# Earlier normalisation/transposition of the input groups ahead of the first w_in column, with an explicit wait for the HGRN lower bounds

A Trainium2 kernel in Tile, reviewed for correctness before it was run.

## The reference

~~~python
import jax, jax.numpy as jnp
from jax import lax
import numpy as np
D_MODEL = 2048
BATCH = 1
SEQ = 256
DEPTH = 1
PLE_DIM = 256
ATTN_HEADS = 16
ATTN_KV_HEADS = 4
ATTN_HEAD_DIM = 64
ATTN_GROUP = ATTN_HEADS // ATTN_KV_HEADS
ATTN_Q_WIDTH = ATTN_HEADS * ATTN_HEAD_DIM
ATTN_KV_WIDTH = ATTN_KV_HEADS * ATTN_HEAD_DIM
WINDOW = 128
ATTN_BLOCK = 128
ROPE_THETA = 10000.0
HGRN_WIDTH = D_MODEL // 2
HGRN_EXPAND = 128
HGRN_HEADS = HGRN_WIDTH // HGRN_EXPAND
HGRN_DK = HGRN_EXPAND
HGRN_DV = HGRN_WIDTH // HGRN_HEADS
HGRN_CHUNK = 64
D_FF = ((8 * D_MODEL + 3 * 256 - 1) // (3 * 256)) * 256
RMS_EPS = 1e-6
IN_SIZES = (ATTN_Q_WIDTH, ATTN_KV_WIDTH, ATTN_KV_WIDTH,
            HGRN_HEADS * HGRN_DK, HGRN_HEADS * HGRN_DK, HGRN_HEADS * HGRN_DV, HGRN_HEADS * HGRN_DV,
            D_MODEL, D_MODEL)
IN_WIDTH = sum(IN_SIZES)
kernel_name = "hybrid_swa_sink_hgrn2_gated_block"
def rms_norm(x, gain):
    xf = x.astype(jnp.float32)
    y = xf * lax.rsqrt(jnp.mean(xf * xf, axis=-1, keepdims=True) + RMS_EPS)
    return (y * gain.astype(jnp.float32)).astype(x.dtype)
def rotary(t, positions):
    half = t.shape[-1] // 2
    inv_freq = ROPE_THETA ** (-jnp.arange(half, dtype=jnp.float32) / half)
    ang = positions.astype(jnp.float32)[..., None] * inv_freq
    cos = jnp.cos(ang)[:, :, None, :]
    sin = jnp.sin(ang)[:, :, None, :]
    t1 = t[..., :half].astype(jnp.float32)
    t2 = t[..., half:].astype(jnp.float32)
    return jnp.concatenate([t1 * cos - t2 * sin, t2 * cos + t1 * sin], axis=-1).astype(t.dtype)
def sliding_window_attention(q, k, v, sinks):
    B, S, _, D = q.shape
    nb = S // ATTN_BLOCK
    qb = q.reshape(B, nb, ATTN_BLOCK, ATTN_KV_HEADS, ATTN_GROUP, D)
    def band(t):
        tp = jnp.pad(t, ((0, 0), (ATTN_BLOCK, 0), (0, 0), (0, 0)))
        tb = tp.reshape(B, nb + 1, ATTN_BLOCK, ATTN_KV_HEADS, D)
        return jnp.concatenate([tb[:, :-1], tb[:, 1:]], axis=2)
    kb, vb = band(k), band(v)
    scores = jnp.einsum('bnqhgd,bnkhd->bnhgqk', qb, kb,
                        preferred_element_type=jnp.float32) * (D ** -0.5)
    qi = jnp.arange(ATTN_BLOCK)[:, None] + ATTN_BLOCK
    ki = jnp.arange(2 * ATTN_BLOCK)[None, :]
    local = (ki <= qi) & (qi - ki < WINDOW)
    not_pad = (jnp.arange(nb) > 0)[:, None, None] | (ki >= ATTN_BLOCK)[None]
    valid = local[None] & not_pad
    scores = jnp.where(valid[None, :, None, None], scores, -jnp.inf)
    sink = jnp.broadcast_to(
        sinks.astype(jnp.float32).reshape(1, 1, ATTN_KV_HEADS, ATTN_GROUP, 1, 1),
        scores.shape[:-1] + (1,))
    probs = jax.nn.softmax(jnp.concatenate([scores, sink], axis=-1), axis=-1)[..., :-1]
    out = jnp.einsum('bnhgqk,bnkhd->bnqhgd', probs.astype(v.dtype), vb)
    return out.reshape(B, S, ATTN_HEADS * D)
def hgrn2_recurrence(q, f_logit, i, lb):
    B, S = q.shape[0], q.shape[1]
    nc = S // HGRN_CHUNK
    lb = lb.astype(jnp.float32)
    z = f_logit.astype(jnp.float32)
    log_f = jnp.log(lb + (1.0 - lb) * jax.nn.sigmoid(z))
    k = (1.0 - lb) * jax.nn.sigmoid(-z)
    qf = jax.nn.silu(q.astype(jnp.float32)) * (HGRN_DK ** -0.5)
    vf = i.astype(jnp.float32)
    def to_chunks(t):
        return t.reshape(B, nc, HGRN_CHUNK, HGRN_HEADS, t.shape[-1]).transpose(1, 0, 3, 2, 4)
    qc, kc, vc = to_chunks(qf), to_chunks(k), to_chunks(vf)
    bc = jnp.cumsum(to_chunks(log_f), axis=3)
    causal = jnp.tril(jnp.ones((HGRN_CHUNK, HGRN_CHUNK), dtype=bool))
    def step(state, inp):
        q_c, k_c, v_c, b_c = inp
        b_last = b_c[:, :, -1:, :]
        o_inter = jnp.einsum('bhtk,bhkv->bhtv', q_c * jnp.exp(b_c), state)
        diff = b_c[:, :, :, None, :] - b_c[:, :, None, :, :]
        decay = jnp.exp(jnp.where(causal[:, :, None], diff, -jnp.inf))
        scores = jnp.einsum('bhtk,bhsk,bhtsk->bhts', q_c, k_c, decay)
        o_intra = jnp.einsum('bhts,bhsv->bhtv', scores, v_c)
        new_state = (jnp.exp(b_last[:, :, 0, :])[..., None] * state
                     + jnp.einsum('bhsk,bhsv->bhkv', k_c * jnp.exp(b_last - b_c), v_c))
        return new_state, o_inter + o_intra
    state0 = jnp.zeros((B, HGRN_HEADS, HGRN_DK, HGRN_DV), jnp.float32)
    _, o = lax.scan(step, state0, (qc, kc, vc, bc))
    return o.transpose(1, 0, 3, 2, 4).reshape(B, S, HGRN_HEADS, HGRN_DV).astype(q.dtype)
def setup_inputs(seed: int = 0) -> dict:
    key = jax.random.key(seed)
    ks = jax.random.split(key, 20)
    def dense(k, fan_in, fan_out):
        return jax.random.normal(k, (DEPTH, fan_in, fan_out), jnp.float32) * fan_in ** -0.5
    def gain(k, n):
        return 1.0 + 0.02 * jax.random.normal(k, (DEPTH, n), jnp.float32)
    return {
        "x": jax.random.normal(ks[0], (BATCH, SEQ, D_MODEL), jnp.float32),
        "p": jax.random.normal(ks[1], (DEPTH, BATCH, SEQ, PLE_DIM), jnp.float32),
        "positions": jnp.broadcast_to(jnp.arange(SEQ, dtype=jnp.int32), (BATCH, SEQ)),
        "g_mix_pre": gain(ks[2], D_MODEL),
        "w_in": dense(ks[3], D_MODEL, IN_WIDTH),
        "attn_sinks": jax.random.normal(ks[4], (DEPTH, ATTN_HEADS), jnp.float32),
        "hgrn_lb_logits": 0.5 * jax.random.normal(ks[5], (DEPTH + 1, HGRN_HEADS * HGRN_DK), jnp.float32),
        "hgrn_gnorm": gain(ks[6], HGRN_DV),
        "w_attn_branch": dense(ks[7], ATTN_Q_WIDTH, D_MODEL),
        "w_hgrn_branch": dense(ks[8], HGRN_HEADS * HGRN_DV, D_MODEL),
        "w_out": dense(ks[9], D_MODEL, D_MODEL),
        "g_mix_post": gain(ks[10], D_MODEL),
        "g_ffn_pre": gain(ks[11], D_MODEL),
        "w_gate_up": dense(ks[12], D_MODEL, 2 * D_FF),
        "w_down": dense(ks[13], D_FF, D_MODEL),
        "g_ffn_post": gain(ks[14], D_MODEL),
        "g_ple_pre": gain(ks[15], D_MODEL),
        "w_ple_gate": dense(ks[16], D_MODEL, D_MODEL),
        "w_ple_proj": dense(ks[17], PLE_DIM, D_MODEL),
        "g_ple_post": gain(ks[18], D_MODEL),
    }
def reference(x, p, positions, g_mix_pre, w_in, attn_sinks, hgrn_lb_logits, hgrn_gnorm,
              w_attn_branch, w_hgrn_branch, w_out, g_mix_post, g_ffn_pre, w_gate_up, w_down,
              g_ffn_post, g_ple_pre, w_ple_gate, w_ple_proj, g_ple_post):
    B, S, _ = x.shape
    split_at = np.cumsum(IN_SIZES)[:-1].tolist()
    lb_all = jnp.cumsum(jax.nn.softmax(hgrn_lb_logits.astype(jnp.float32), axis=0), axis=0)
    for layer in range(DEPTH):
        h = rms_norm(x, g_mix_pre[layer])
        proj = h @ w_in[layer]
        aq, ak, av, hq, hf, hi, hg, gate_a, gate_b = jnp.split(proj, split_at, axis=-1)
        aq = rotary(aq.reshape(B, S, ATTN_HEADS, ATTN_HEAD_DIM), positions)
        ak = rotary(ak.reshape(B, S, ATTN_KV_HEADS, ATTN_HEAD_DIM), positions)
        av = av.reshape(B, S, ATTN_KV_HEADS, ATTN_HEAD_DIM)
        y_attn = sliding_window_attention(aq, ak, av, attn_sinks[layer])
        o = hgrn2_recurrence(hq.reshape(B, S, HGRN_HEADS, HGRN_DK),
                             hf.reshape(B, S, HGRN_HEADS, HGRN_DK),
                             hi.reshape(B, S, HGRN_HEADS, HGRN_DV),
                             lb_all[layer].reshape(HGRN_HEADS, HGRN_DK))
        o = rms_norm(o, hgrn_gnorm[layer]) * jax.nn.silu(hg.reshape(B, S, HGRN_HEADS, HGRN_DV))
        y_hgrn = o.reshape(B, S, HGRN_HEADS * HGRN_DV)
        merged = (jax.nn.sigmoid(gate_a) * (y_attn @ w_attn_branch[layer])
                  + jax.nn.sigmoid(gate_b) * (y_hgrn @ w_hgrn_branch[layer]))
        x = x + rms_norm(merged @ w_out[layer], g_mix_post[layer])
        h = rms_norm(x, g_ffn_pre[layer])
        gate, up = jnp.split(h @ w_gate_up[layer], 2, axis=-1)
        x = x + rms_norm((jax.nn.silu(gate) * up) @ w_down[layer], g_ffn_post[layer])
        ple_gate = jax.nn.sigmoid(rms_norm(x, g_ple_pre[layer]) @ w_ple_gate[layer])
        e = (p[layer].astype(x.dtype) @ w_ple_proj[layer]) * ple_gate
        x = x + rms_norm(e, g_ple_post[layer])
    return x
_drawn_inputs = setup_inputs
def setup_inputs(seed=0):
    import zlib
    import numpy as np
    out = dict(_drawn_inputs(seed))
    spreads = {}
    factors = {'attn_sinks': 3.072,
     'hgrn_gnorm': 3.813,
     'g_mix_post': 3.904,
     'g_ffn_pre': 3.956,
     'g_ffn_post': 18.174,
     'g_ple_pre': 31.549,
     'g_ple_post': 25.215}
    for name, (base, spread) in spreads.items():
        noise = np.random.default_rng([zlib.crc32(name.encode()), seed]).standard_normal(out[name].shape)
        drawn = base * np.exp(spread * noise) if base else spread * noise
        out[name] = __import__('jax').numpy.asarray(drawn.astype(out[name].dtype))
    for name, factor in factors.items():
        out[name] = (out[name] * factor).astype(out[name].dtype)
    return out
~~~

## The kernel before

This version passed the check below.

Parts that the change does not touch are left out, as marked.

~~~python
import heapq
import math
from functools import partial
from collections import deque
from contextlib import ExitStack
import numpy as np
import concourse.bass as bass
import concourse.tile as tile
from concourse import mybir
from concourse._compat import with_exitstack
F32 = mybir.dt.float32
F32R = mybir.dt.float32r
I32 = mybir.dt.int32
AF = mybir.ActivationFunctionType
ALU = mybir.AluOpType
AX = mybir.AxisListType
P = 128
D = 2048
NB = 512
DFF = 5632
NJ = DFF // NB
NS = 59
EPS = 1e-6
NEG = -1.0e30
RND = 12582912.0
TABLES = (AF.Sigmoid, AF.Silu, AF.Exp, AF.Ln, AF.Sin)
TABLE_LOAD = 1.3
SPLIT, LOADED, PACE = 7, 5, 2.3
EXTRA = 6
LAG = 6
WIDE, SMALL = 0.227, 0.11
LATENCY = 0.2
MIXER = [5, 3, 7, 2, 6, 4, 8, 0, 11, 15, 1, 12, 9, 10, 16, 13, 17, 14, 18]
KGROUPS = [(0, 1), (2, 3), (4, 5), (6, 7), (8, 9, 10)]
# ... lines 35 to 59 left out
def block_kernel(ctx: ExitStack, tc: tile.TileContext, I, out: bass.AP):
    nc = tc.nc
    cst = ctx.enter_context(tc.tile_pool(name="cst", bufs=1))
    slots = ctx.enter_context(tc.tile_pool(name="slots", bufs=1))
    wraw = ctx.enter_context(tc.tile_pool(name="wraw", bufs=LOADED))
    wsplit = ctx.enter_context(tc.tile_pool(name="wsplit", bufs=SPLIT + 1))
    psum = ctx.enter_context(tc.tile_pool(name="psum", bufs=1, space=bass.MemoryType.PSUM))
# ... lines 67 to 70 left out
    class InOrder:
        def __init__(self, engine, us, per):
            self.engine, self.us, self.per, self.until, self.table = engine, us, per, 0.0, None
        def estimate(self, name, o, a, kw):
# ... lines 75 to 77 left out
            table = next((x for x in a if x in TABLES), None)
            us = self.us + self.per * n + (TABLE_LOAD if table not in (None, self.table) else 0.0)
            self.table = table or self.table
            outs = [x for x in (o, kw.get("accum_out")) if x is not None]
            ins = [x for x in (*a, *kw.values()) if hasattr(x, "shape")]
            start = max([clock[0], self.until] + [written.get(key(x), 0.0) for x in outs + ins])
# ... lines 84 to 93 left out
    V = InOrder(nc.vector, 0.08, 0.00105)
    A = InOrder(nc.scalar, 0.16, 0.00095)
    G, T, S = InOrder(nc.gpsimd, 0.6, 0.002), InOrder(nc.tensor, 0.0, 0.0), InOrder(nc.sync, 0.0, 0.0)
# ... lines 97 to 105 left out
    def step(gen):
        to = next(gen, None)
        if to is not None:
            if to is T:
                due = clock[0] + 0.2 + LATENCY
# ... lines 111 to 120 left out
    def pump():
        while waiting and waiting[0][0] <= clock[0]:
            step(heapq.heappop(waiting)[2])
    def hurry(done):
        while not done():
            step(heapq.heappop(waiting)[2])
    def nm(s):
# ... lines 128 to 130 left out
    def slot(s, shape=(P, NB), dt=F32):
        i = free_slots.popleft()
        t = slots.tile(list(shape), dt, tag=f"s{i}", name=nm(s))
        owner[id(t)] = i, t
        return t
    def free(*tiles):
        for t in tiles:
            free_slots.append(owner.pop(id(t))[0])
    def small(s, n=1):
        return cst.tile([P, n], F32, tag=nm(s), name=nm(s))
    banks, bank_of = deque(range(8)), {}
    def bank(s):
        i = banks.popleft()
        t = psum.tile([P, NB], F32, tag=f"b{i}", name=nm(s))
        bank_of[id(t)] = i, t
        return t
    def drop(ps):
        banks.append(bank_of.pop(id(ps))[0])
    def acc():
        hurry(lambda: banks)
        return bank("acc")
    def misc():
        while len(banks) < 3:
            yield 0.3
        return bank("misc")
# ... lines 156 to 173 left out
    in_pool, calm = deque(), [False]
    def load_pair():
        w, k, col = plan.pop()
        raw = wraw.tile([P, 2, NB], F32, tag="raw", name=nm("raw"))
        S.dma_start(raw, D2[w][k * P:(k + 2) * P, col:col + NB].rearrange("(c p) n -> p c n", p=P))
        loaded.append((w, k, col, raw))
    def split_pair():
        w, k, col, raw = loaded.popleft()
        if len(in_pool) < SPLIT + 1:
            hi = wsplit.tile([P, 2, NB], F32R, tag="wh", name=nm("wh"))
            lo = wsplit.tile([P, 2, NB], F32R, tag="wl", name=nm("wl"))
            act(hi, raw, AF.Copy)
            tt(lo, raw, hi.bitcast(F32), ALU.subtract)
            parts, done = [(hi[:, j, :], lo[:, j, :]) for j in range(2)], in_pool.popleft
            in_pool.append(k)
        else:
            parts = [(slot("wh", dt=F32R), slot("wl", dt=F32R)) for j in range(2)]
            for j in range(2):
                act(parts[j][0], raw[:, j, :], AF.Copy)
            for j in range(2):
                tt(parts[j][1], raw[:, j, :], parts[j][0].bitcast(F32), ALU.subtract)
            done = partial(free, *parts[0], *parts[1])
        ready.append(((w, k, col), parts, done))
    def prefetch():
        while loaded and (len(ready) < 2 or (
                not calm[0] and len(ready) + held[0] < depth[0] and clock[0] > paced[0])):
            paced[0] = max(paced[0], clock[0] - PACE) + PACE
            split_pair()
            if plan:
                load_pair()
    def terms(ps, lhs, k, parts, start, stop):
        xh, xl = lhs(k)
        wh, wl = parts
        mm(ps, xh, wh, t=WIDE, start=start, stop=False)
        mm(ps, xl, wh, t=WIDE, start=False, stop=False)
        mm(ps, xh, wl, t=WIDE, start=False, stop=stop)
    def stream(pss, lhs, w, ks, col, start=True, stop=True, lag=0, evac=None, last=False):
        n = len(ks) // 2
        pairs = {}
        def use(c, i):
            k = ks[2 * i]
            for j in range(2):
                terms(pss[c], lhs[c], k + j, pairs[i][0][j], start and i == 0 and j == 0,
                      stop and i == n - 1 and j == 1)
                if j == 0:
                    pump()
            if evac and i == n - 1:
                evac(c, pss[c])
        for i in range(n + lag):
            if lag and i in (lag, n):
                calm[0] = i == n and last
            if i < n:
                what, *pairs[i] = ready.popleft()
                assert what == (w, ks[2 * i], col), (what, w, ks[2 * i], col)
                held[0] += 1
                use(0, i)
                prefetch()
                pump()
            if i >= lag:
                use(1, i - lag)
                pairs[i - lag][1]()
                held[0] -= 1
                prefetch()
                pump()
    def block(w, ks, col, lhs, evac, lag=0, last=False):
        stream([acc(), acc()], lhs, w, ks, col, lag=lag, evac=evac, last=last)
    def lookup(groups):
        def there(g):
            return g in groups if isinstance(groups, dict) else len(groups) > g and groups[g] is not None
        def f(k):
            hurry(lambda: there(k // 4))
            hi, lo = groups[k // 4]
            return hi[:, k % 4, :], lo[:, k % 4, :]
        f.groups = groups
        return f
    def free_groups(groups):
        for pair in groups:
            free(*pair)
    junk = cst.tile([P, NB], mybir.dt.bfloat16, name="junk")
    table_row = cst.tile([1, 8], F32, name="table_row")
    def table(f):
        act(table_row, mhalf[:1], f)
    def square_sum(o, src, n=NB):
        act(junk[:, :n], src, AF.Square, accum_out=o)
    def transpose4(src):
        ps = yield from misc()
        for i in range(4):
            transpose(ps[:, cols(i)], src[:, cols(i)], ident)
        return ps
    def split(src, to, at):
        hi = slot("hi", (P, 4, P), F32R)
        lo = slot("lo", (P, 4, P), F32R)
        hf = hi.rearrange("p c t -> p (c t)")
        act(hf, src, AF.Copy)
        yield A
        tt(lo.rearrange("p c t -> p (c t)"), src, hf.bitcast(F32), ALU.subtract)
        to[at] = hi, lo
    def rstd(ss, n, width, m=1):
        t = ss
        if n > 1:
            t = small("ms", m)
            V.tensor_reduce(t, ss[:, :n], AX.X, ALU.add)
        u = small("mse", m)
        ts(u, t[:, :m], 1.0 / width, ALU.mult, EPS, ALU.add)
        r = small("rstd", m)
        G.tensor_tensor(r, u, mhalf[:, :m], ALU.pow)
        return r
    class Normed:
        def __init__(self, gcol0):
            self.gcol0, self.groups, self.ss, self.squared, self.r = gcol0, [None] * 4, small("ss", 4), 0, None
        def square(self, g, xt):
            self.squared += 1
            square_sum(self.ss[:, g:g + 1], xt)
        def hi(self, g, ps):
            c0 = self.gcol0 + 4 * g
            gain = [gcol[:, c0 + i:c0 + i + 1] for i in range(4)]
            hi = slot("hi", (P, 4, P), F32R)
            for i in range(4):
                act(hi[:, i, :], ps[:, cols(i)], AF.Copy, scale=gain[i])
            def lo():
                t = slot("lo", (P, 4, P), F32R)
                for i in range(4):
                    stt(t[:, i, :], ps[:, cols(i)], gain[i], hi[:, i, :].bitcast(F32), ALU.mult, ALU.subtract)
                drop(ps)
                self.groups[g] = hi, t
            return lo
        def add(self, g, xt):
            ps = yield from transpose4(xt)
            yield T
            lo = self.hi(g, ps)
            yield A
            lo()
        def ready(self):
            while self.r is None or clock[0] < self.due:
                yield 0.3
        def done(self):
            hurry(lambda: self.squared == 4)
            return rstd(self.ss, 4, D)
    x2 = I["x"].rearrange("o (c p) d -> (o c) p d", p=P)
    dram = ctx.enter_context(tc.tile_pool(name="dram", bufs=1, space=bass.MemoryType.DRAM))
    def load_x(c, g):
        t = slot("x")
        S.dma_start(t, x2[c, :, g * NB:(g + 1) * NB])
        return t
    ident = cst.tile([P, P], F32, name="ident")
    S.dma_start(ident, I["c_ident"])
    p2 = I["p"].rearrange("l o (c p) d -> p (l o c) d", p=P)
    pin = slot("pin")
    S.dma_start(pin.rearrange("p (c d) -> p c d", c=2), p2)
    xin = [[], []]
    for n, then_x in ((1, 1), (2, 1), (2, 2)):
        for _ in range(n):
            load_pair()
        for _ in range(then_x):
            for c in range(2):
                xin[c].append(load_x(c, len(xin[c])))
    gcol = cst.tile([P, 64], F32, name="gcol")
    mhalf = cst.tile([P, 8], F32, name="mhalf")
    V.memset(mhalf, -0.5)
    ones = cst.tile([P, P], F32, name="ones")
    V.memset(ones, 1.0)
    def gain_columns(names, at):
        row = slot("grow")
        n = 0
        for name in names:
            src = I[name].rearrange("o (c p) -> (o c) p", p=P)
            (A if at == 0 else G).dma_start(row[n:n + src.shape[0], :P], src)
            n += src.shape[0]
        if at:
            yield 10.0
        else:
            act(mhalf[:, 7:8], mhalf[:, 0:1], AF.Copy)
        ps = yield from misc()
        transpose(ps[:, :n], row[:n, :P], ident[:n, :n])
        V.tensor_copy(gcol[:, at:at + n], ps[:, :n])
        drop(ps)
        free(row)
    chain(gain_columns(["g_mix_pre"], 0))
    pT = {}
    def transpose_p():
        ps = yield from transpose4(pin)
        yield from split(ps, pT, 0)
        drop(ps)
        free(pin)
    chain(transpose_p())
    hurry(lambda: 0 in pT)
    lrow = slot("lrow")
    G.dma_start(lrow[:8, :256].rearrange("p (l d) -> p l d", d=P),
                I["hgrn_lb_logits"].rearrange("l (c p) -> c l p", p=P))
    ctri = slot("ctri")
    G.dma_start(ctri[:, :288], I["c_tri"])
    tri, stri, invf = ctri[:, 0:P], ctri[:, P:2 * P], ctri[:, 256:288]
    cmask = slot("cmask")
    G.dma_start(cmask[:, :320], I["c_lmask"])
    amask = slot("amask")
    G.dma_start(amask[:, :256], I["c_amask"])
    sinks = amask[:, 256:272]
    G.dma_start(sinks, I["attn_sinks"].rearrange("o h -> (o h)").partition_broadcast(P))
    posi = cst.tile([P, 2], I32, name="posi")
    G.dma_start(posi, I["positions"].rearrange("o (c p) -> p (o c)", p=P))
    lbs, oml = [slot("lb"), slot("lb")], [slot("oml"), slot("oml")]
    def lower_bounds():
        l0, l1, lm = lrow[:8, 0:P], lrow[:8, P:256], lrow[:8, 256:384]
        tt(lm, l0, l1, ALU.max)
        tt(l0, l0, lm, ALU.subtract)
        tt(l1, l1, lm, ALU.subtract)
        yield V
        act(lrow[:8, 0:256], lrow[:8, 0:256], AF.Exp)
        yield A
        tt(lm, l0, l1, ALU.add)
        V.reciprocal(lm, lm)
        tt(l0, l0, lm, ALU.mult)
        yield V
        lbd = dram.tile([8, P], F32, name="lbd")
        G.dma_start(lbd, l0)
        for g in range(2):
            G.dma_start(lbs[g], lbd[4 * g:4 * g + 4, :].rearrange("c p -> (c p)").partition_broadcast(P))
        free(lrow)
        yield 12.0
        for g in range(2):
            ts(oml[g], lbs[g], -1.0, ALU.mult, 1.0, ALU.add)
    K16 = list(range(16))
    projd = [[dram.tile([P, NB], F32, name=nm("projd")) for _ in range(4)] for _ in range(2)]
    norms = [Normed(0), Normed(0)]
    def p_lookup(c):
        return lambda k: (pT[0][0][:, 2 * c + k, :], pT[0][1][:, 2 * c + k, :])
    def add_xg(g):
        for c in range(2):
            chain(norms[c].add(g, xin[c][g]))
    def squares_x():
        for g in range(4):
            for c in range(2):
                yield A
                norms[c].square(g, xin[c][g])
                free(xin[c][g])
    def ev_p(n):
        def f(c, ps):
            t = slot("proj")
            act(t, ps, AF.Copy) if c == 0 else V.tensor_copy(t, ps)
            drop(ps)
            G.dma_start(projd[c][n], t)
            free(t)
        return f
    prefetch()
    for n in range(4):
        stream([acc(), acc()], [p_lookup(0), p_lookup(1)], "w_ple_proj", [0, 1], n * NB, evac=ev_p(n))
        if n in (0, 2):
            add_xg(n // 2)
    free(*pT[0])
    hT = [lookup(n.groups) for n in norms]
    first = [acc(), acc()]
    for g in range(4):
        for h in range(2):
            stream(first, hT, "w_in", [4 * g + 2 * h, 4 * g + 2 * h + 1], 5 * NB, g + h == 0, g + h == 4)
            if g in (1, 2) and h == 0:
                add_xg(g + 1)
        if g == 0:
            chain(lower_bounds())
        if g == 2:
            chain(squares_x())
        depth[0] += 1
    r1 = [n.done() for n in norms]
    rope = [{}, {}]
    def rotary_tables():
        n = 64
        posf = small("posf", 2)
        V.tensor_copy(posf, posi)
        work = slot("rot")
        used = [0]
        def tmp():
            used[0] += n
            return work[:, used[0] - n:used[0]]
        def rint(o, a, s):
            ts(o, a, s, ALU.mult, RND, ALU.add)
            ts(o, o, RND, ALU.subtract)
        two_pi = 2.0 * math.pi
        def parts(v):
            hi = math.floor(v * 512.0) / 512.0
            return hi, v - hi
        m2a, m2b = parts(2.0 ** 20 % two_pi)
        m1a, m1b = parts(2.0 ** 10 % two_pi)
        pa, pb = parts(two_pi)
        ang = tmp()
        for c in range(2):
            ts(ang[:, 32 * c:32 * c + 32], invf, posf[:, c:c + 1], ALU.mult)
        k2, k1, s, q, u = (tmp() for _ in range(5))
        yield 1.0
        rint(k2, ang, 2.0 ** -20)
        stt(ang, k2, -2.0 ** 20, ang, ALU.mult, ALU.add)
        rint(k1, ang, 2.0 ** -10)
        stt(ang, k1, -2.0 ** 10, ang, ALU.mult, ALU.add)
        ts(s, k1, m1a, ALU.mult)
        stt(s, k2, m2a, s, ALU.mult, ALU.add)
        yield 1.0
        tt(q, s, ang, ALU.add)
        rint(q, q, 1.0 / two_pi)
        stt(s, q, -pa, s, ALU.mult, ALU.add)
        tt(s, s, ang, ALU.add)
        ts(u, k1, m1b, ALU.mult)
        stt(u, k2, m2b, u, ALU.mult, ALU.add)
        stt(u, q, -pb, u, ALU.mult, ALU.add)
        tt(s, s, u, ALU.add)
        yield 1.0
        rint(q, s, 1.0 / two_pi)
        stt(s, q, -pa, s, ALU.mult, ALU.add)
        stt(s, q, -pb, s, ALU.mult, ALU.add)
        yield 1.0
        stt(u, s, -1.0, s, ALU.mult, ALU.max)
        ts(k1, s, 0.0, ALU.is_ge, 2.0, ALU.mult)
        ts(k1, k1, -1.0, ALU.add)
        ts(k2, u, -1.0, ALU.mult, math.pi, ALU.add)
        tt(k2, k2, u, ALU.min)
        ts(u, u, -1.0, ALU.mult, math.pi / 2, ALU.add)
        yield V
        act(u, u, AF.Sin)
        act(k2, k2, AF.Sin)
        yield 3.0
        tt(k2, k2, k1, ALU.mult)
        for c in range(2):
            t = slot("rope")
            at = 0
            for name, extra in (("k", 1.0), ("q", 0.125)):
                cr, sr, nr = (t[:, at + 32 * i:at + 32 * i + 32] for i in range(3))
                at += 96
                ts(cr, u[:, 32 * c:32 * c + 32], r1[c], ALU.mult, extra, ALU.mult)
                ts(sr, k2[:, 32 * c:32 * c + 32], r1[c], ALU.mult, extra, ALU.mult)
                ts(nr, sr, -1.0, ALU.mult)
                rope[c][name] = cr, sr, nr
            rope[c]["tile"] = t
            yield 1.0
        free(work)
    LN2 = math.log(2.0)
    BIG = 2.0 ** 80
    hg_lf, hg_k, hg_q, hg_v, hg_o = {}, {}, {}, {}, {}
    neg_r, r_q = [small("neg_r"), small("neg_r")], [small("r_q"), small("r_q")]
    for c in range(2):
        ts(neg_r[c], r1[c], -1.0, ALU.mult)
        ts(r_q[c], r1[c], 128.0 ** -0.5, ALU.mult)
    def evac_hf(g):
        def f(c, ps):
            s1, k, t = slot("f"), slot("k"), slot("t")
            act(s1, ps, AF.Sigmoid, scale=r1[c])
            act(k, ps, AF.Sigmoid, scale=neg_r[c])
            drop(ps)
            yield A
            tt(k, k, oml[g], ALU.mult)
            tt(s1, s1, oml[g], ALU.mult)
            tt(s1, s1, lbs[g], ALU.add)
            yield V
            ts(t, s1, 2.0 ** -40, ALU.is_lt, BIG, ALU.mult)
            stt(s1, t, 1.0, s1, ALU.add, ALU.mult)
            yield V
            act(s1, s1, AF.Ln)
            yield A
            stt(s1, t, -80.0 * LN2 / BIG, s1, ALU.mult, ALU.add)
            free(t)
            hg_lf[c, g], hg_k[c, g] = s1, k
            if c == 1:
                free(lbs[g], oml[g])
        return lambda c, ps: chain(f(c, ps))
    def evac_hq(g):
        def f(c, ps):
            q = slot("q")
            act(q, ps, AF.Sigmoid, scale=r1[c])
            yield A
            stt(q, ps, r_q[c], q, ALU.mult, ALU.mult)
            drop(ps)
            hg_q[c, g] = q
        return lambda c, ps: chain(f(c, ps))
    def evac_hi(g):
        def f(c, ps):
            v = slot("v")
            act(v, ps, AF.Copy, scale=r1[c])
            drop(ps)
            hg_v[c, g] = v
        return f
    scT = [slot("scT"), slot("scT")]
    for t in scT:
        G.memset(t, 0.0)
    hstate = {}
    yhT = [[None, None], [None, None]]
    def hgrn_core(c, g):
        while not all((c, g) in d for d in (hg_lf, hg_k, hg_q, hg_v)):
            yield 1.0
        yield V
        lf, k, q, v = hg_lf.pop((c, g)), hg_k.pop((c, g)), hg_q.pop((c, g)), hg_v.pop((c, g))
        sc = scT[c]
        ps = yield from misc()
        for h in range(4):
            mm(ps[:, cols(h)], lf[:, cols(h)], tri, start=True, stop=True)
        bT, qT, kT = slot("bT"), slot("qT"), slot("kT")
        yield T
        act(bT, ps, AF.Copy)
        drop(ps)
        ps = yield from transpose4(q)
        yield T
        act(qT, ps, AF.Copy)
        drop(ps)
        ps = yield from transpose4(k)
        yield T
        act(kT, ps, AF.Copy)
        drop(ps)
        xs = [slot("xx"), slot("xx")]
        def factors(lev):
            w = 1 << lev
            n = 256 // w
            def blk(t):
                return t.rearrange("p (n two w) -> p n two w", two=2, w=w)
            b, qv, kv = blk(bT), blk(qT), blk(kT)
            xx = xs[lev % 2]
            if lev == 0:
                e = xx[:, :256].rearrange("p (n w) -> p n w", w=1)
                tt(e, b[:, :, 1, :], b[:, :, 0, :], ALU.subtract)
                yield V
                act(e, e, AF.Exp)
                yield A
                tt(e, e, qv[:, :, 1, :], ALU.mult)
                tt(e, e, kv[:, :, 0, :], ALU.mult)
                return
            mid = b[:, :, 0, w - 1:w].broadcast_to([P, n, w])
            if lev < 5:
                el, er = blk(xx)[:, :, 0, :], blk(xx)[:, :, 1, :]
            else:
                el, er = (xx[:, cols(i, 256)].rearrange("p (n w) -> p n w", w=w) for i in range(2))
            tt(er, b[:, :, 1, :], mid, ALU.subtract)
            tt(el, mid, b[:, :, 0, :], ALU.subtract)
            yield V
            act(xx, xx, AF.Exp)
            yield A
            tt(er, er, qv[:, :, 1, :], ALU.mult)
            tt(el, el, kv[:, :, 0, :], ALU.mult)
        def scores(lev):
            w = 1 << lev
            nb = 64 // w
            def blk(t):
                return t.rearrange("p (n two w) -> p n two w", two=2, w=w)
            def right(t):
                return t.rearrange("p (h n two w) -> p h n two w", h=4, two=2, w=w)[:, :, :, 1, :]
            xx = xs[lev % 2]
            ps = yield from misc()
            if lev == 0:
                mm(ps[:, :256], ones, xx[:, :256], start=True, stop=True)
            else:
                for h in range(4):
                    if lev < 5:
                        xh = xx[:, cols(h)]
                        mm(ps[:, cols(h, 64)], xh, blk(xh)[:, :, 1, :], t=0.2, start=True, stop=True)
                    else:
                        mm(ps[:64, cols(h, 64)], xx[:, cols(h, 64)], xx[:, cols(4 + h, 64)],
                           start=True, stop=True)
            pv = ps[:, :256].rearrange("p (h t) -> p h t", h=4)
            if lev < 5:
                V.copy_predicated(
                    right(sc),
                    cmask[:, cols(lev, 64)].rearrange("p (n w) -> p n w", w=w).unsqueeze(1)
                    .broadcast_to([P, 4, nb, w]).bitcast(I32),
                    pv.rearrange("p h (n w) -> p h n w", w=w))
            elif lev == 5:
                V.tensor_copy(heads(sc)[0:32, :, 32:64], pv[0:32, :, 0:32])
                V.tensor_copy(heads(sc)[64:96, :, 96:128], pv[32:64, :, 32:64])
            else:
                V.tensor_copy(heads(sc)[0:64, :, 64:128], pv[0:64, :, :])
            drop(ps)
        yield A
        for lev in range(7):
            yield from factors(lev)
            yield V
            yield from scores(lev)
        d = small("d", 4)
        for h in range(4):
            V.tensor_tensor_reduce(xs[0][:, cols(h)], q[:, cols(h)], k[:, cols(h)], 1.0, 0.0,
                                   ALU.mult, ALU.add, d[:, h:h + 1])
        free(q)
        ke = xs[1]
        if c == 0:
            ps = yield from misc()
            mm(ps, stri, lf, t=0.9, start=True, stop=True)
            yield T
            act(ke, ps, AF.Exp)
            drop(ps)
            yield A
            tt(ke, ke, k, ALU.mult)
            yield V
            ps = yield from misc()
            for h in range(4):
                mm(ps[:, cols(h)], ke[:, cols(h)], v[:, cols(h)], start=True, stop=True)
            yield T
            st = slot("st")
            act(st, ps, AF.Copy)
            hstate[g] = st
            drop(ps)
        else:
            act(ke, bT, AF.Exp)
            yield A
            tt(ke, ke, qT, ALU.mult)
            yield V
            while g not in hstate:
                yield 1.0
        free(lf, k, kT, bT, qT)
        po = yield from misc()
        for h in range(4):
            mm(po[:, cols(h)], sc[:, cols(h)], v[:, cols(h)], start=True, stop=c == 0)
            if c == 1:
                mm(po[:, cols(h)], ke[:, cols(h)], hstate[g][:, cols(h)], start=False, stop=True)
        o = slot("o")
        ss = small("hss", 4)
        yield T
        for h in range(4):
            stt(o[:, cols(h)], v[:, cols(h)], d[:, h:h + 1], po[:, cols(h)], ALU.mult, ALU.add)
        drop(po)
        yield V
        for h in range(4):
            square_sum(ss[:, h:h + 1], o[:, cols(h)], P)
        yield A
        free(v, *xs)
        if c == 1:
            free(hstate.pop(g))
        hg_o[c, g] = o, rstd(ss, 1, P, 4)
    def hgrn(c):
        for g in range(2):
            yield from hgrn_core(c, g)
    def evac_hg(g):
        def f(c, ps):
            s1 = slot("sg")
            act(s1, ps, AF.Sigmoid, scale=r1[c])
            yield A
            stt(s1, ps, r1[c], s1, ALU.mult, ALU.mult)
            drop(ps)
            while (c, g) not in hg_o:
                yield 1.0
            yield G
            o, r = hg_o.pop((c, g))
            for h in range(4):
                stt(o[:, cols(h)], o[:, cols(h)], r[:, h:h + 1], s1[:, cols(h)], ALU.mult, ALU.mult)
            yield V
            ps = yield from transpose4(o)
            free(o)
            yield T
            act(s1, ps, AF.Copy, scale=gcol[:, 48:49])
            drop(ps)
            yield A
            yield from split(s1, yhT[c], g)
            free(s1)
        return lambda c, ps: chain(f(c, ps))
    kTp = [slot("kTp").rearrange("p (g k) -> p g k", g=2) for _ in range(2)]
    for t in kTp:
# ... lines 720 to 762 left out
    def attention(c, n):
        while (c, n) not in qrot:
            yield 1.0
        yield V
# ... lines 767 to 778 left out
        def weights(g, j0):
            ps = yield from misc()
            for i in range(per):
                mm(ps[:, cols(i, nk * P)], qT[:, cols(j0 + i)], kTp[n][:, g, 0:nk * P],
                   t=0.14, start=True, stop=True)
            s = slot("s")
            hb = 4 * g + j0
# ... lines 786 to 831 left out
    def attend(n):
        while n and yaT[1][0] is None:
            yield 1.0
        for c in range(2):
# ... lines 836 to 959 left out
    def swiglu(j):
# ... lines 961 to 969 left out
        def ev_u(c, ps):
            def f():
                while sg[c] is None:
                    yield 0.3
                t = sg[c]
# ... lines 975 to 989 left out
    def act_parts(pair, gi):
        hurry(lambda: all(actT[c][j] is not None for c in range(2) for j in KGROUPS[gi]))
        parts = [{}, {}]
        def f():
# ... lines 994 to 1009 left out
    for at, (pair, gi) in enumerate(steps):
# ... lines 1011 to 1020 left out
        for n in range(2):
            col = (2 * pair + n) * NB
            last = pair == n == 1
            def evac(c, ps_c):
                collect(2 * pair + n, c, ps_c)
                if last:
                    apply(c, norm3[c])
            end = last and gi == 4
            stream(ps[n], lhs, "w_down", ks, col, gi == 0, gi == 4, LAG * end, evac if gi == 4 else None, end)
        for c in range(2):
# ... lines 1031 to 1075 left out
    for n in range(4):
        block("w_ple_gate", K16, n * NB, h3T, ev_s(n), LAG * (n in (0, 3)))
    hurry(lambda: not waiting)
_INS = ["x", "p", "positions", "g_mix_pre", "w_in", "attn_sinks", "hgrn_lb_logits", "hgrn_gnorm",
        "w_attn_branch", "w_hgrn_branch", "w_out", "g_mix_post", "g_ffn_pre", "w_gate_up", "w_down",
        "g_ffn_post", "g_ple_pre", "w_ple_gate", "w_ple_proj", "g_ple_post"]
_OUT = (1, 256, 2048)
def _constants():
# ... lines 1084 to 1089 left out
    ctri = np.concatenate([tri, stri, np.tile(inv_freq.astype(np.float32), (P, 1))], axis=1)
# ... lines 1091 to 1093 left out
    for lev in range(5):
        w = 1 << lev
        t = np.array([b * 2 * w + w + o for b in range(64 // w) for o in range(w)])
        levels.append((i[:, None] // (2 * w) == t[None, :] // (2 * w)) & (i[:, None] % (2 * w) < w))
    lmask = np.concatenate(levels, axis=1).astype(np.float32)
    return {"c_ident": ident, "c_tri": ctri, "c_lmask": lmask, "c_amask": amask}
def kernel(**inputs):
# ... lines 1101 to 1106 left out
    for name, a in host.items():
        arrays[f"in_{name}"] = a
        aps[name] = nc.dram_tensor(f"in_{name}", a.shape, mybir.dt.from_np(a.dtype), kind="ExternalInput").ap()
    out = nc.dram_tensor("out_0", _OUT, F32, kind="ExternalOutput").ap()
# ... lines 1111 to 1115 left out
~~~

## The change

The four 512-column groups of x are transposed, scaled by the gain and split into high and low parts before the first `w_in` column consumes them. The change starts groups 2 and 3 earlier: group 2 after the last `w_ple_proj` block and group 3 after the first `w_in` pair. The tensor engine then should not stand waiting for a group that was only just begun. Since emission is no longer pulled forward by those waits, the forget-gate evacuation now waits on a `bounded` flag that `lower_bounds` sets once `oml` has been written.

~~~diff
--- before.py
+++ after.py
@@ -370,8 +370,9 @@
     sinks = amask[:, 256:272]
     G.dma_start(sinks, I["attn_sinks"].rearrange("o h -> (o h)").partition_broadcast(P))
     posi = cst.tile([P, 2], I32, name="posi")
     G.dma_start(posi, I["positions"].rearrange("o (c p) -> p (o c)", p=P))
+    bounded = []
     lbs, oml = [slot("lb"), slot("lb")], [slot("oml"), slot("oml")]
     def lower_bounds():
         l0, l1, lm = lrow[:8, 0:P], lrow[:8, P:256], lrow[:8, 256:384]
         tt(lm, l0, l1, ALU.max)
@@ -391,8 +392,9 @@
         free(lrow)
         yield 12.0
         for g in range(2):
             ts(oml[g], lbs[g], -1.0, ALU.mult, 1.0, ALU.add)
+        bounded.append(True)
     K16 = list(range(16))
     projd = [[dram.tile([P, NB], F32, name=nm("projd")) for _ in range(4)] for _ in range(2)]
     norms = [Normed(0), Normed(0)]
     def p_lookup(c):
@@ -416,18 +418,18 @@
         return f
     prefetch()
     for n in range(4):
         stream([acc(), acc()], [p_lookup(0), p_lookup(1)], "w_ple_proj", [0, 1], n * NB, evac=ev_p(n))
-        if n in (0, 2):
-            add_xg(n // 2)
+        if n in (0, 2, 3):
+            add_xg(n - n // 2)
     free(*pT[0])
     hT = [lookup(n.groups) for n in norms]
     first = [acc(), acc()]
     for g in range(4):
         for h in range(2):
             stream(first, hT, "w_in", [4 * g + 2 * h, 4 * g + 2 * h + 1], 5 * NB, g + h == 0, g + h == 4)
-            if g in (1, 2) and h == 0:
-                add_xg(g + 1)
+            if g + h == 0:
+                add_xg(3)
         if g == 0:
             chain(lower_bounds())
         if g == 2:
             chain(squares_x())
@@ -515,8 +517,10 @@
             act(s1, ps, AF.Sigmoid, scale=r1[c])
             act(k, ps, AF.Sigmoid, scale=neg_r[c])
             drop(ps)
             yield A
+            while not bounded:
+                yield 1.0
             tt(k, k, oml[g], ALU.mult)
             tt(s1, s1, oml[g], ALU.mult)
             tt(s1, s1, lbs[g], ALU.add)
             yield V
~~~

## The check

The check is the build for the chip, then a run in the instruction-level simulator with its race detector on. The run must end, and the outputs must be finite and agree with the reference within bounds. The ways it can end:

A. it passes
B. a data race: two accesses to the same memory (SBUF, PSUM or DRAM) that nothing orders, a PSUM bank conflict among them
C. a semaphore race: a wait that different increments can meet, or an increment or clear that is not ordered with a wait and can change what the wait sees
D. deadlock or hang: instructions wait on each other for ever, whether the build finds the cycle, the simulator stops, or the run times out
E. NaN or inf turns up in an output or on the way
F. wrong values: finite, but they differ from the reference by more than the check allows
G. a read of memory that was never written or still holds another tile's data, or an access out of bounds
H. the build refuses the kernel: no space, an operand or instruction that the hardware rules do not allow, or a check of the builder such as low-precision accumulation
I. the chip stops the program with an error

## The review, before the run

**Coverage of the groups.** `add_xg(n - n // 2)` for n = 0, 2, 3 gives groups 0, 1, 2. `g + h == 0` holds only at (0,0) and gives group 3. Each group is built once, before the `lookup` that needs it. `stop` at `g + h == 4` still means only (3,1).

**Lifetime of x.** `squares_x` is still chained after g == 2 and is the only place that frees `xin`. The transposes that read `xin` are now emitted earlier, so no free can overtake a read. All x loads are issued on `S` before any weight load that must wait for a `wraw` buffer. A transpose of group 2 ahead of `w_in` therefore cannot block its own input.

**PSUM banks.** There are eight.
- `ev_p` drops its bank as soon as its copy is emitted.
- `first` holds two, each `add` holds one until `lo()`, and `misc` takes one only when at least three are free, so `acc` always finds a bank.
- Worst moment, after (0,0): two for `first`, two for group 2, perhaps two left from group 1. Two remain, and group 3 polls.
- Once group 1 has dropped its banks, four are free and both group 3 chains get one.

**Spin inside `hurry`.** `hurry` does not visibly advance `clock`. A poller yielding 0.3 could starve the chain it needs, if group 1 were missing at g = 1 while group 3 polled.
- A pair costs 12 × 0.227 = 2.7 us. Group 1 starts near 8.2 us and is needed near 16.3 us.
- ScalarE work emitted by then is about five pair copies at 1.13, three evacuations at 0.65, the p split and two adds at 2.2 each. That is roughly 13 us.
- Group 1 should be done about 3 us early, so that `hurry` should find it there.

**Slots.** `slot` does `popleft` with no check.
- After `free(*pT[0])` the count is x 8, h 16, constants 3, `lbs`/`oml` 4, `lrow` 1: 32 of 59, plus four per pair outside the split pool.
- The old version held the same x and h slots around g == 2, with `depth` two higher, so the early peak does not grow.
- The guard can keep the two `t` tiles of `evac_hf(0)` a few microseconds longer, well before the HGRN core needs its slots.

**Lower bounds.** `lower_bounds` yields through V, A, V and then 12.0, so `oml` is emitted about when the first column ends. Without waits that pop the heap early, `evac_hf` could reach `tt(k, k, oml[g], ALU.mult)` first and read an unwritten tile. `while not bounded` closes this. The flag is appended after both `ts(oml[g], ...)`, and those follow the loads of `lbs`.

**Order of c = 0 and c = 1 after the wait.** `free(lbs[g], oml[g])` runs in the c = 1 chain.
- If c = 1 wakes first, it queues three V operations of about 0.62 us each and yields V, so it is due at least 2 us later.
- c = 0 wakes within 1.0 us, and the heap serves it first. Its reads of `oml` and `lbs` are emitted before c = 1 reaches the free, several stages on.

**New poller against `hurry`.** Between the first evacuation and `bounded`, all h groups exist and banks are free, so neither `lookup` nor `acc` has to pop the heap.

**Dependencies and numerics.** Tile derives the semaphores from accesses, including the DRAM tile `lbd` and the shared reads of a PSUM bank by ScalarE and VectorE. Operands, shapes and arithmetic are unchanged, so values should match the old version.

**Least trust:** the emission-time schedule, meaning slot headroom and polling under `hurry`, because it rests on estimated times and partly hidden code.

Chances: A 83%, B 1%, C 1%, D 4%, E 1%, F 2%, G 3%, H 5%, I 0%.

Forecast: A

## The result

The version passed the check. It also gave the right result on a Trainium2 chip.

## An earlier try

An earlier version of this change read memory that it had not written, or went out of bounds:

~~~text
RuntimeError: Attempt to read data for sbuf tensor oml_27_137 (id: 36) accessed memory that's uninitialized
~~~

From that version to this one:

~~~diff
--- before.py
+++ after.py
@@ -365,18 +365,19 @@
     tri, stri, invf = ctri[:, 0:P], ctri[:, P:2 * P], ctri[:, 256:288]
     cmask = slot("cmask")
     G.dma_start(cmask[:, :320], I["c_lmask"])
     amask = slot("amask")
     G.dma_start(amask[:, :256], I["c_amask"])
     sinks = amask[:, 256:272]
     G.dma_start(sinks, I["attn_sinks"].rearrange("o h -> (o h)").partition_broadcast(P))
     posi = cst.tile([P, 2], I32, name="posi")
     G.dma_start(posi, I["positions"].rearrange("o (c p) -> p (o c)", p=P))
+    bounded = []
     lbs, oml = [slot("lb"), slot("lb")], [slot("oml"), slot("oml")]
     def lower_bounds():
         l0, l1, lm = lrow[:8, 0:P], lrow[:8, P:256], lrow[:8, 256:384]
         tt(lm, l0, l1, ALU.max)
         tt(l0, l0, lm, ALU.subtract)
         tt(l1, l1, lm, ALU.subtract)
         yield V
         act(lrow[:8, 0:256], lrow[:8, 0:256], AF.Exp)
         yield A
@@ -386,18 +387,19 @@
         yield V
         lbd = dram.tile([8, P], F32, name="lbd")
         G.dma_start(lbd, l0)
         for g in range(2):
             G.dma_start(lbs[g], lbd[4 * g:4 * g + 4, :].rearrange("c p -> (c p)").partition_broadcast(P))
         free(lrow)
         yield 12.0
         for g in range(2):
             ts(oml[g], lbs[g], -1.0, ALU.mult, 1.0, ALU.add)
+        bounded.append(True)
     K16 = list(range(16))
     projd = [[dram.tile([P, NB], F32, name=nm("projd")) for _ in range(4)] for _ in range(2)]
     norms = [Normed(0), Normed(0)]
     def p_lookup(c):
         return lambda k: (pT[0][0][:, 2 * c + k, :], pT[0][1][:, 2 * c + k, :])
     def add_xg(g):
         for c in range(2):
             chain(norms[c].add(g, xin[c][g]))
     def squares_x():
@@ -510,18 +512,20 @@
         ts(neg_r[c], r1[c], -1.0, ALU.mult)
         ts(r_q[c], r1[c], 128.0 ** -0.5, ALU.mult)
     def evac_hf(g):
         def f(c, ps):
             s1, k, t = slot("f"), slot("k"), slot("t")
             act(s1, ps, AF.Sigmoid, scale=r1[c])
             act(k, ps, AF.Sigmoid, scale=neg_r[c])
             drop(ps)
             yield A
+            while not bounded:
+                yield 1.0
             tt(k, k, oml[g], ALU.mult)
             tt(s1, s1, oml[g], ALU.mult)
             tt(s1, s1, lbs[g], ALU.add)
             yield V
             ts(t, s1, 2.0 ** -40, ALU.is_lt, BIG, ALU.mult)
             stt(s1, t, 1.0, s1, ALU.add, ALU.mult)
             yield V
             act(s1, s1, AF.Ln)
             yield A
~~~

## Which parts matter

Each of these was run through the same check:

- the change without its part at lines 395 to 395 (from `K16 = list(range(16))`) of the kernel before: was refused by the build ("IndexError: pop from an empty deque /   line 221, in use: evac(c, pss[c]) /   line 758, in f: m1, m2 = rotate(ps, 8, rope[c]["q"])")
- the change without its part at lines 420 to 421 (from `if n in (0, 2):`) of the kernel before: was refused by the build ("IndexError: index out of range /   line 216, in use: terms(pss[c], lhs[c], k + j, pairs[i][0][j], start and i == 0 and j == 0, /   line 205, in terms: xh, xl = lhs(k)")

## Why

**The lower bounds.** This was the riskiest place, and the runs decide it.
- `lower_bounds` is a generator. It loads `lbs`, then does `yield 12.0`, and only then emits `ts(oml[g], lbs[g], -1.0, ALU.mult, 1.0, ALU.add)`.
- The 12.0 is an estimate on the builder's own clock. Tile orders accesses in the order in which the code emits them, so a read emitted before the write has no producer to wait for.
- Column 5 is the first `w_in` column streamed, and `evac_hf` reads `oml`. After g == 0, six pairs remain at 12 × 0.227 = 2.7 us each, about 16.3 us. `lower_bounds` needs three engine waits plus 12.0, so the two come close.
- The earlier try had the moved groups without the flag. It stopped with "Attempt to read data for sbuf tensor oml_27_137 (id: 36) accessed memory that's uninitialized". The flag was the only difference shown, and with it the check passes.

**What the flag guarantees.** `bounded.append(True)` stands after both `ts(oml[g], ...)`. `while not bounded` stands before `tt(k, k, oml[g], ALU.mult)`, the first reader. The writes are therefore emitted before the reads, whatever the estimates say. The loads of `lbs` come earlier in the same generator, so they are covered too.

**The flag must also be set.** Without `bounded.append(True)` the build stopped with "IndexError: pop from an empty deque", in `m1, m2 = rotate(ps, 8, rope[c]["q"])`. An explanation that fits is as follows.
- No `evac_hf` chain finishes, so `hg_lf` and `hg_k` stay empty and `hgrn_core` polls.
- If columns stream in `MIXER` order, by column 0 these hold slots: f, k and t for two columns and two halves (12), q and v (8), `lbs` and `oml` (4), the h groups (16), constants (3), `scT`, `kTp` and `rope` (6).
- That is 49 before anything in the left-out lines, against `NS = 59`. That the empty deque is the slot list is inferred, because `rotate` is left out.

**Each group built once.** `add_xg(n - n // 2)` for n = 0, 2, 3 gives 0, 1, 2, and `if g + h == 0` adds group 3. With the old `if n in (0, 2)` kept, group 2 is never chained. The build then stopped with "IndexError: index out of range" under `xh, xl = lhs(k)`. That fits `hurry` popping the heap until it was empty and `heapq.heappop` failing.

**Frees of the x tiles.** `squares_x` alone frees `xin`, and it is still chained after g == 2. The transposes of groups 2 and 3 are now chained earlier than before, and those of groups 0 and 1 where they were.

**Banks and slots.** `misc` polls until three banks are free, so two stay for `acc`. The overlap of eight x and sixteen h slots starts earlier. At g == 2 the old version could hold the same slots, with the same `depth`. The pass shows that both supplies last.

**Order of the two halves.** The c = 1 chain frees `lbs[g]` and `oml[g]`. After the guard it still yields V, V and A before that, while c = 0 polls every 1.0. No line forces c = 0 to read first; the pass shows that it read before another tile took those slots.

**Not settled.** Why the old version passed without a flag is not shown. One reading is that `hurry` in `lookup` or in `done` popped `lower_bounds` early, because the group work stood later in ScalarE's queue. No run separates these. How much margin the estimated schedule has, and whether the change saves time, is not run.

## On a chip

The result states that this version also gave the right values on a Trainium2 chip, so correctness there is not left open for that run. What stays open is speed: the emission order comes from the code's own estimates (such as the 2.3 of `PACE` and `yield 12.0`), and no timing is shown.

## The review in hindsight

The forecast was right. The deciding step was the paragraph on the lower bounds. It put the emission of `oml` "about when the first column ends", named `tt(k, k, oml[g], ALU.mult)` as the read that could come first, and closed it with `while not bounded`, since "The flag is appended after both `ts(oml[g], ...)`". The earlier try failed on that very tensor, so the hazard was real and not only possible.

The check that groups 0 to 3 are each built once also matters. The run with the old `if n in (0, 2)` shows what a missing group does.

One step was weaker than it read. The review took it that waits popping the heap had protected the old version. The code allows that, but no run shows it. The note that `hurry` "does not visibly advance `clock`" was a fair doubt. It was closed by a time estimate and not by a line of code. The claim that no `hurry` has to pop the heap while the new poller runs rests on the code for the h groups, since the first column has consumed all four, but for the banks it was only stated.

## What to carry to other kernels

When a builder emits instructions from generators on an estimated clock, a fixed delay such as `yield 12.0` does not order a write before its reader. Moving unrelated work can reverse them, so set a flag after the write is emitted and make every chain that reads the data wait on it before its first read. The flag orders emission alone; the engines still need the dependency that Tile derives from that order. When such a flag is added, check that it is always set, because a chain that polls for ever keeps its buffers. When calls that produce groups are moved between loops, list the index each call yields and see that every index appears once.
